# A change to a kernel

A Trainium2 kernel in raw Bass. Each change is traced through the code before it is run; then its result is given, and at the end why.

## The inputs

From the reference program:

~~~python
D_MODEL = 1024
BATCH = 1
SEQ = 1024
DEPTH = 1
DEC_BATCH = 8
DEC_SEQ = 4
PAST_LEN = 4096
PAGE_SIZE = 128
N_HEADS = 16
HEAD_DIM = 64
N_KV_HEADS = 4
GROUP = N_HEADS // N_KV_HEADS
WINDOW = 128
ATTN_BLOCK = 128
ROPE_THETA = 10000.0
Q_W = N_HEADS * HEAD_DIM
KV_W = N_KV_HEADS * HEAD_DIM
D_CONV = 1024
CONV_WIDTH = 3
PEER_HEADS = 8
N_KEYS = 128
N_EXPERTS = N_KEYS * N_KEYS
PEER_TOPK = 16
PEER_QDIM = 256
PEER_HALF = PEER_QDIM // 2
PEER_BLOCK = 128
IN_SIZES = (Q_W, KV_W, KV_W, D_CONV, D_CONV, D_CONV, D_MODEL, D_MODEL)
D_IN = Q_W + 2 * KV_W + 3 * D_CONV + 2 * D_MODEL
EPS = 1e-6
NEG = -1e30
kernel_name = 'hybrid_swa_shortconv_peer_adaln_step'
_drawn_inputs = setup_inputs
def setup_inputs(seed: int = 0) -> dict:
    key = jax.random.key(seed)
    ks = jax.random.split(key, 24)
    f = jnp.float32
    nrm = lambda k, shp, s: jax.random.normal(k, shp, f) * s
    return {
        'x_prompt': nrm(ks[0], (BATCH, SEQ, D_MODEL), 1.0),
        'x_sample': nrm(ks[1], (DEC_BATCH, DEC_SEQ, D_MODEL), 1.0),
        'c_prompt': nrm(ks[2], (BATCH, D_MODEL), 1.0),
        'c_sample': nrm(ks[3], (DEC_BATCH, D_MODEL), 1.0),
        'cache_win_k': nrm(ks[4], (DEPTH, DEC_BATCH, WINDOW, N_KV_HEADS, HEAD_DIM), 1.0),
        'cache_win_v': nrm(ks[5], (DEPTH, DEC_BATCH, WINDOW, N_KV_HEADS, HEAD_DIM), 1.0),
        'state_conv': nrm(ks[6], (DEPTH, DEC_BATCH, CONV_WIDTH - 1, D_CONV), 0.5),
        'w_ada': nrm(ks[7], (DEPTH, D_MODEL, 6 * D_MODEL), 0.5 * D_MODEL ** -0.5),
        'b_ada': nrm(ks[8], (DEPTH, 6 * D_MODEL), 0.01),
        'norm1': 1.0 + nrm(ks[9], (DEPTH, D_MODEL), 0.02),
        'w_in': nrm(ks[10], (DEPTH, D_MODEL, D_IN), D_MODEL ** -0.5),
        'q_norm': 1.0 + nrm(ks[11], (DEPTH, HEAD_DIM), 0.02),
        'k_norm': 1.0 + nrm(ks[12], (DEPTH, HEAD_DIM), 0.02),
        'attn_sinks': nrm(ks[13], (DEPTH, N_HEADS), 0.5),
        'conv_w': nrm(ks[14], (DEPTH, CONV_WIDTH, D_CONV), CONV_WIDTH ** -0.5),
        'w_attn_o': nrm(ks[15], (DEPTH, Q_W, D_MODEL), Q_W ** -0.5),
        'w_conv_o': nrm(ks[16], (DEPTH, D_CONV, D_MODEL), D_CONV ** -0.5),
        'w_out': nrm(ks[17], (DEPTH, D_MODEL, D_MODEL), D_MODEL ** -0.5),
        'norm2': 1.0 + nrm(ks[18], (DEPTH, D_MODEL), 0.02),
        'w_peer_q': nrm(ks[19], (DEPTH, D_MODEL, PEER_HEADS * PEER_QDIM), D_MODEL ** -0.5),
        'peer_sub_keys': nrm(ks[20], (DEPTH, PEER_HEADS, 2, N_KEYS, PEER_HALF), PEER_HALF ** -0.5),
        'peer_u': nrm(ks[21], (DEPTH, N_EXPERTS, D_MODEL), D_MODEL ** -0.5),
        'peer_v': nrm(ks[22], (DEPTH, N_EXPERTS, D_MODEL), PEER_HEADS ** -0.5),
    }
def setup_inputs(seed=0):
    import zlib
    import numpy as np
    out = dict(_drawn_inputs(seed))
    spreads = {}
    factors = {'b_ada': 3.142, 'q_norm': 8.0, 'k_norm': 3.129, 'attn_sinks': 64.0, 'norm2': 6.605}
    for name, (base, spread) in spreads.items():
        noise = np.random.default_rng([zlib.crc32(name.encode()), seed]).standard_normal(out[name].shape)
        drawn = base * np.exp(spread * noise) if base else spread * noise
        out[name] = __import__('jax').numpy.asarray(drawn.astype(out[name].dtype))
    for name, factor in factors.items():
        out[name] = (out[name] * factor).astype(out[name].dtype)
    return out
~~~

## The kernel

This version passes the check below. Parts that the changes do not touch are left out, as marked.

~~~python
from contextlib import ExitStack
import numpy as np
import concourse.bass as bass
from concourse import mybir
ALU = mybir.AluOpType
ACT = mybir.ActivationFunctionType
F32 = mybir.dt.float32
F32R = mybir.dt.float32r
U32 = mybir.dt.uint32
AX = mybir.AxisListType.X
P = 128
D = 1024
DK = D // P
SEQ = 1024
DEC_B, DEC_T = 8, 4
NS = DEC_B * DEC_T
T = SEQ + NS
NT = SEQ // P
PAST = 4096
NH, NKV, HD = 16, 4, 64
# ... lines 21 to 23 left out
KVW = NKV * HD
QKVW = NH * HD + 2 * KVW
QKW = NQK * HD
CB = T // 3
PH, TOPK, NKEYS, PHALF = 8, 16, 128, 128
# ... lines 29 to 32 left out
NMOD = 12
# ... lines 34 to 36 left out
def hold(eng, sem, value):
    eng.wait_ge(sem, value)
    if not isinstance(value, int):
        eng.nop(nofuse=True)
class Steps:
    def __init__(self, eng, sem, base=0, own=False):
        self.eng, self.sem, self.base, self.n, self.own = eng, sem, base, 0, own
# ... lines 44 to 51 left out
def bc(ap, shape):
    return ap.to_broadcast(shape)
def tile_cols(i):
    return bass.ds(i * P, P) if not isinstance(i, int) else slice(i * P, i * P + P)
def tile_rows(i, rows):
    if isinstance(i, int):
        return slice(i * P, i * P + rows)
    return bass.ds(i * P, rows)
class Memory:
    def __init__(self, nc, ctx):
        self.nc, self.ctx, self.nums = nc, ctx, []
    def sb(self, name, shape, dt=F32):
        return self.ctx.enter_context(self.nc.sbuf_tensor(name, shape, dt))
    def ps(self, name, shape):
        return self.ctx.enter_context(self.nc.psum_tensor(name, shape, F32))
    def sem(self, name):
        h = self.ctx.enter_context(self.nc.semaphore(name))
        self.nums.append(h.num)
        return h
class HighMemory(Memory):
    def __init__(self, nc, ctx, size):
        super().__init__(nc, ctx)
        self.at = HighMemory.END - size
    END = 229344
    def sb(self, name, shape, dt=F32):
        at = self.at
        size = 4
        for n in shape[1:]:
            size *= n
        self.at += -(-size // 32) * 32
        assert self.at <= HighMemory.END, (name, self.at)
        return self.nc.alloc_sbuf_tensor_at(name, shape, dt, offset=at)
# ... lines 84 to 86 left out
        NR = 1 + DEC_B
# ... lines 88 to 93 left out
        early, late = hT.rearrange("p k n -> p (k n)"), attnT.rearrange("p k n -> p (k n)")
# ... lines 95 to 101 left out
        c_loaded, rows_loaded, c_tanh, silu_ready = m.sem("c_loaded"), m.sem("rows_loaded"), m.sem("c_tanh"), m.sem("silu_ready")
# ... lines 103 to 173 left out
def qkv_stage(nc, d, ident, w_qkv, h_hi, h_lo, attnT, qk_s, v_s):
    R = GRP * DEC_T
# ... lines 176 to 188 left out
        half = m.sb("neg_half", [P, NQK])
        ss = m.sb("ss", [P, 1])
        rs = m.sb("rs", [P, 1])
# ... lines 192 to 211 left out
        psT = m.ps("psT_qkv", [P, 8, P])
# ... lines 213 to 233 left out
        def rows_of(n):
            return NS if n == 0 else P
# ... lines 236 to 248 left out
            def load_x(n):
                if n:
                    sp.wait_ge(h_step, n)
                sp.dma_start(x[0:rows_of(n), :], d["x"][dram_rows(n), :]).then_inc(x_loaded, 16)
# ... lines 253 to 579 left out
            def turn(srcs, use, rows=P):
                if use > 1:
                    pe.wait_ge(psT_free, use - 1)
                for j, src in enumerate(srcs):
                    mm = nc.tensor.transpose(psT[:, j, 0:rows], src, ident[0:rows, 0:rows])
                mm.then_inc(psT_full, 1)
# ... lines 586 to 613 left out
            def score(b):
                pe.wait_ge(k_moved, b + 1)
                pe.wait_ge(q_moved, NKV)
                if b:
                    pe.wait_ge(scores_moved, b)
                for g in range(NKV):
                    qs = qT_s[:, b, g].rearrange("p h t -> p (h t)")
                    nc.tensor.matmul(psS[0:R, g, 0:WIN], qs, kcT[:, g, :], start=True, stop=True)
                    mm = nc.tensor.matmul(psS[0:R, g, WIN:KN], qs, kn[:, g, b * DEC_T:(b + 1) * DEC_T], start=True, stop=True)
                mm.then_inc(scores, 1)
# ... lines 624 to 680 left out
        self.hi = [sb(f"w_hi{q}", [P, DK, P], F32R) for q in range(2)]
        self.lo = [sb(f"w_lo{q}", [P, DK, P], F32R) for q in range(2)]
# ... lines 683 to 685 left out
    def load(self, sp, n, q):
        if not (isinstance(n, int) and n < 2):
            sp.wait_ge(self.lo_ready, n - 1)
        sp.dma_start(self.raw[q][:], self.dram[n]).then_inc(self.loaded[q], 16)
# ... lines 690 to 698 left out
        passes = [(self.hi[q], hi), (self.hi[q], lo), (self.lo[q], hi)]
# ... lines 700 to 703 left out
def pairs(eng, body, chunks=DK):
# ... lines 705 to 711 left out
BLOCK_COLS = [slice(j * CB, (j + 1) * CB) for j in range(3)]
# ... lines 713 to 734 left out
        psT = m.ps("psT", [P, 8, P])
# ... lines 736 to 809 left out
            def score(i, g):
                if g or i:
                    pe.wait_ge(scores_moved, NKV * i + g)
                if g == 0:
                    pe.wait_ge(qk_loaded, 32 + 48 * i)
                for a in range(GRP // 2):
                    for b in range(2):
                        half = slice(b * HD, (b + 1) * HD)
                        mm = nc.tensor.matmul(psS[:, 2 * b + a, :], qT[half, 2 * g + a, :], kband[half, g, :, :].rearrange("p b n -> p (b n)"), start=True, stop=True)
                mm.then_inc(scores, 1)
# ... lines 820 to 1029 left out
class LateMods:
    FIRST = 4
    NR = 1 + DEC_B
# ... lines 1033 to 1038 left out
        self.rows = [m.sb(f"mod_rows{b}", [self.NR, 512]) for b in range(2)]
# ... lines 1040 to 1043 left out
        self.stored = [m.sem(f"late_stored{b}") for b in range(2)]
# ... lines 1045 to 1054 left out
    def load_bias(self, sp, c):
# ... lines 1056 to 1058 left out
        sp.dma_start(self.bias[:], self.d["b_ada"][n * 512:(n + 1) * 512].partition_broadcast(self.NR)).then_inc(self.bias_loaded, 16)
    def store(self, sp, c):
        n = self.FIRST + c
        if self.scaled(c):
            sp.wait_ge(self.rows_ready, n - 7)
        sp.wait_ge(self.added, c + 1)
        sp.dma_start(self.d["modrows"][:, n * 512:(n + 1) * 512], self.rows[c % 2][:]).then_inc(self.stored[c % 2], 16)
    def scaled(self, c):
        return self.FIRST + c in (8, 9)
    def products(self, pe, c):
        if c == 0:
            pe.wait_ge(self.small_loaded, 48)
# ... lines 1071 to 1082 left out
    def move_parts(self, act, c):
# ... lines 1084 to 1086 left out
        self.nc.scalar.activation(self.parts[:], self.acc[:], ACT.Copy).then_inc(self.parts_ready, 1)
    def add_bias(self, dve, c):
        dve.wait_ge(self.summed, c + 1)
        dve.wait_ge(self.bias_loaded, 16 * (c + 1))
        if c >= 2:
            dve.wait_ge(self.stored[c % 2], 16 * (c // 2))
        rows = self.rows[c % 2]
        self.nc.vector.tensor_tensor(rows[:], self.total[0:self.NR, :], self.bias[:], ALU.add).then_inc(self.added, 1)
        if self.scaled(c):
            at = (self.FIRST + c - 8) * 512
            dve.wait_ge(self.added, c + 1)
            self.nc.vector.scalar_tensor_tensor(rows[:], rows[:], 1.0, self.norm[:, at:at + 512], ALU.add, ALU.mult).then_inc(self.rows_ready, 1)
def merge_stage(nc, d, full, hi, lo, w, w_out):
    with ExitStack() as ctx:
# ... lines 1101 to 1112 stand in the diff
        @block.sync
        def _(sp):
            for g in range(2):
                sp.dma_start(th[g][:], d["gates"][g, 0]).then_inc(gate_loaded[g], 16)
            late.load_small(sp)
            late.load_w(sp, 0)
            late.load_bias(sp, 0)
            for c in range(DK):
                if c + 1 < DK:
# ... lines 1122 to 1124 left out
                    late.load_w(sp, c + 1)
                    w.load(sp, CONV_UNITS + 2 * c + 3, 1)
                else:
                    sp.wait_ge(w.block_done, done(c, 0, 2))
                    sp.dma_start(w_out, d["w_out"]).then_inc(d["w_out_loaded"], 16)
# ... lines 1130 to 1139 stand in the diff
        @block.tensor
        def _(pe):
            for c in range(DK):
                for p in range(MERGE_PARTS):
                    pe.wait_ge(w.lo_ready, CONV_UNITS + 2 * c + p + 1)
# ... lines 1145 to 1154 left out
        def _(act):
# ... lines 1156 to 1158 left out
            def turn(c, i, p):
                n = CONV_UNITS + 2 * c + p + 1
                w.split_hi(nc, act, n, 1 - p, (CONV_UNITS // 2) + c + p)
            for c in range(DK):
                for p in range(MERGE_PARTS):
                    if c == 0:
                        split(p)
# ... lines 1166 to 1171 stand in the diff
                for j in range(3):
                    dve.wait_ge(src_hi[p], j + 1)
                    cols = BLOCK_COLS[j]
                    nc.vector.tensor_tensor(lo[p][:, :, cols], full[p][:, :, cols], hi[p][:, :, cols].bitcast(F32), ALU.subtract).then_inc(src_lo[p], 1)
            def chunk(c, b, i, first=False, last=False):
# ... lines 1177 to 1184 left out
                for j in range(3):
                    cols = BLOCK_COLS[j]
# ... lines 1187 to 1191 left out
                for j in range(3):
                    cols = BLOCK_COLS[j]
                    dve.wait_ge(w.block_done, done(c, 1, j))
# ... lines 1195 to 1200 stand in the diff
EIGHTS = slice(0, 8), slice(8, 16)
class TopK:
    TOP = 19
    UNITS = PH * (NT + 1)
    def __init__(self, nc, m, d, ident, w):
        self.nc, self.ident, self.w = nc, ident, w
        self.keys = m.sb("sub_keys", [P, 2 * PH, NKEYS])
        self.h2T = m.sb("h2T_now", [P, DK, P])
# ... lines 1209 to 1215 left out
        self.top = m.sb("top_scores", [P, 2, TOPK])
        self.topi = m.sb("top_keys", [P, 2, TOPK], U32)
        self.topf = m.sb("top_keys_f", [P, 2, TOPK])
        self.cand = m.sb("pair_scores", [P, TOPK, TOPK])
        self.cand2 = m.sb("pair_scores_rest", [P, TOPK * TOPK])
        self.cs = m.sb("best_scores", [P, TOPK])
        self.ci = m.sb("best_pairs", [P, TOPK], U32)
# ... lines 1223 to 1228 left out
        bank_q = m.ps("ps_query", [P, 4, P])
        self.psq, self.psT = bank_q[:, 0:2, :].rearrange("p a n -> p (a n)"), bank_q[:, 2:4, :]
# ... lines 1231 to 1236 stand in the diff
        self.x_turned, self.idsT_ready, self.gatesT_ready = m.sem("x_turned"), m.sem("idsT_ready"), m.sem("gatesT_ready")
    @staticmethod
    def rows_of(k):
        return NS if k >= PH * NT else P
    def load_small(self, sp, d):
# ... lines 1242 to 1255 stand in the diff
            mm = self.nc.tensor.matmul(self.psq[r, :], self.h2T[:, c, r], self.w[:, c, h * 2 * PHALF:(h + 1) * 2 * PHALF], start=(c == 0), stop=(c == DK - 1))
        if part == 3:
            mm.then_inc(self.q_mult, 1)
    def turn_query(self, pe, k):
        r = slice(0, self.rows_of(k))
# ... lines 1261 to 1264 left out
    def score(self, pe, k):
        r = slice(0, self.rows_of(k))
        h = k % PH
        pe.wait_ge(self.qT_moved, k + 1)
        if k:
            pe.wait_ge(self.keys_moved, k)
        if k > PH:
            pe.wait_ge(self.gatesT_ready, (k - 1) // PH)
        elif k == PH:
            pe.wait_ge(self.gatesT_ready, 1)
        for p in range(2):
            mm = self.nc.tensor.matmul(self.pss[r, p, :], self.qT[:, p, r], self.keys[:, 2 * h + p, :], start=True, stop=True)
        mm.then_inc(self.key_mult, 1)
    def turn_ids(self, pe, t):
# ... lines 1279 to 1284 left out
        self.nc.tensor.transpose(self.psX[:, 0, r], self.idf[r, :], self.ident[r, r])
        self.nc.tensor.transpose(self.psX[:, 1, r], self.gates[r, :], self.ident[r, r]).then_inc(self.x_turned, 1)
    def move(self, act, dst, src, full, count, sem):
        act.wait_ge(full, count)
        self.nc.scalar.activation(dst, src, ACT.Copy).then_inc(sem, 1)
# ... lines 1290 to 1301 stand in the diff
        self.nc.scalar.activation(self.ex[r, :], self.cs[r, :], ACT.Exp, bias=self.nmax[r, :], accum_out=self.esum[r, :]).then_inc(self.exp_done, 1)
    def move_turned(self, act, t, quads_done):
        cols = slice(0, NS if t == NT else P)
# ... lines 1305 to 1309 left out
    def best_keys(self, dve, k, half):
        r = slice(0, self.rows_of(k))
        st = Steps(dve, self.top_step, base=self.TOP * k + 4 * half)
        if half == 0:
            dve.wait_ge(self.keys_moved, k + 1)
            for p in range(2):
                st.did(self.nc.vector.max(self.top[r, p, EIGHTS[0]], self.sc[r, p, :]))
            st.wait()
        st.did(self.nc.vector.max_index(self.topi[r, half, EIGHTS[0]], self.top[r, half, EIGHTS[0]], self.sc[r, half, :]))
        st.did(self.nc.vector.match_replace(self.sc2[r, half, :], self.top[r, half, EIGHTS[0]], self.sc[r, half, :], -3.0e38))
        if half == 1:
            st.wait()
            for p in range(2):
                st.did(self.nc.vector.max(self.top[r, p, EIGHTS[1]], self.sc2[r, p, :]))
    def pair_scores(self, dve, k, half):
        rows = self.rows_of(k)
# ... lines 1326 to 1337 left out
    def best_pairs(self, dve, k, half):
# ... lines 1339 to 1353 left out
    def ids_and_gates(self, dve, k, half):
        t, h = divmod(k, PH)
        rows = self.rows_of(k)
        r = slice(0, rows)
        cols = slice(h * TOPK, (h + 1) * TOPK)
# ... lines 1359 to 1365 left out
        else:
# ... lines 1367 to 1371 left out
            self.nc.vector.scalar_tensor_tensor(self.idf[r, cols], self.picked[r, 0, :], float(NKEYS), self.picked[r, 1, :], ALU.mult, ALU.add).then_inc(self.ids_ready, 1)
            dve.wait_ge(self.exp_done, k + 1)
# ... lines 1374 to 1558 stand in the diff
        R = 11
        G = 4
        KT = TopK.UNITS
        QT = P // G
        NQ = QT * NT + NS // G
        AHEAD = 6
        LEAD = 3
        ring = [m.sb(f"rows{r}", [P, 2 * D]) for r in range(R)]
        h2 = [m.sb(f"h2_now{b}", [P, D]) for b in range(2)]
        gt2, x1 = (m.sb(n, [P, D]) for n in ("gt2", "x1_now"))
# ... lines 1569 to 1581 left out
        gt2_loaded, one_step = s("gt2_loaded"), s("one_step")
        landed = [s(f"rows_landed{r}") for r in range(R)]
# ... lines 1584 to 1593 left out
        def unit_at(q):
            k, part = divmod(q + AHEAD, 4)
# ... lines 1596 to 1601 left out
        def _(sp):
            def load_h2(t):
# ... lines 1604 to 1607 left out
                    sp.dma_start(h2[b][:, 0:HALF], d["h2"][tile_rows(t, P), 0:HALF]).then_inc(h2_loaded[b], 16)
                    for c in range(2):
                        sp.dma_start(h2[b][c * 64:c * 64 + 64, HALF:D], d["h2"][t * P + (1 - c) * 64:t * P + (1 - c) * 64 + 64, HALF:D]).then_inc(h2_loaded[b], 16)
                else:
                    for j in range(G):
                        for c in range(2):
                            at, src = NS * ((j + 2 * c) % G), SEQ + 8 * j
# ... lines 1615 to 1617 left out
                    sp.dma_start(x1[:], d["x1"][tile_rows(t, P), :]).then_inc(x1_loaded, 16)
# ... lines 1619 to 1634 left out
            for t in range(NT):
                if t:
                    load_h2(t + 1)
                    store_y(t - 1)
                if t + 2 <= NT:
                    top.load_h2T(sp, d, t + 2)
            store_y(NT - 1)
            for q in range(DEC_B):
                at = NS * (q // 2) + DEC_T * (q % 2)
                sp.dma_start(gt2[at:at + DEC_T, :],
                             d["modrows"][1 + q:2 + q, 5 * D:6 * D].partition_broadcast(DEC_T).rearrange("p a n -> p (a n)")).then_inc(gt2_loaded, 16)
            store_y(NT)
            sp.wait_ge(y_stored, 16 * (NT + G))
        @block.gpsimd
        def _(pool):
            nc.gpsimd.memset(one[:], 0.0).then_inc(one_step, 1)
            hold(pool, one_step, 1)
# ... lines 1652 to 1666 left out
        def _(act):
# ... lines 1668 to 1673 left out
            def topk(q):
                k, part = unit_at(q)
# ... lines 1676 to 1679 left out
                k, part = unit_at(q - 1)
# ... lines 1681 to 1745 left out
        def _(dve):
# ... lines 1747 to 1756 left out
            def gelu_end(q):
# ... lines 1758 to 1766 left out
                col = q % QT
                nc.vector.tensor_tensor(spread[q % 4][:], bc(coef[:].unsqueeze(2), [P, G, NS]),
                                        bc(one[:, NS - 1 - col:2 * NS - 1 - col].unsqueeze(1), [P, G, NS]), ALU.mult).then_inc(spread_ready, 1)
            def topk(q, half):
                k, part = unit_at(q - 1)
                if first <= k < KT:
                    (top.best_keys, top.pair_scores, top.best_pairs, top.ids_and_gates)[part](dve, k, half)
            def finish(t):
                dve.wait_ge(gt2_loaded, 16 * (1 + DEC_B) if t == NT else 16)
                dve.wait_ge(quads_done, QT * t + (NS // G if t == NT else QT))
                dve.wait_ge(x1_loaded, 16 * (t + 1) if t < NT else 16 * (NT + G))
                nc.vector.tensor_tensor(acc[:], acc[:], gt2[:], ALU.mult).then_inc(y_step, 1)
                dve.wait_ge(y_step, t + 1)
                nc.vector.tensor_tensor(x1[:], acc[:], x1[:], ALU.add).then_inc(y_ready, 1)
# ... lines 1781 to 1797 left out
def build(nc, ins, outs):
    d = dict(ins)
    d.update(outs)
    def scratch(name, shape):
        return nc.dram_tensor(name, shape, F32, kind="Internal").ap()
    d["modrows"] = scratch("modrows", (1 + DEC_B, NMOD * 512))
# ... lines 1804 to 1810 stand in the diff
    d["v_rows"] = scratch("v_rows", (NT, P, KVW))
    d["h2T"] = scratch("h2T_d", (NT + 1, P, DK * P))
    with ExitStack() as whole:
        def sb(ctx, name, shape):
            return ctx.enter_context(nc.sbuf_tensor(name, shape, F32))
        def sem(name):
            return whole.enter_context(nc.semaphore(name))
        def over(name, offset, shape, dt):
            return nc.alloc_sbuf_tensor_at(name, shape, dt, offset=offset)[:]
        ident = sb(whole, "ident", [P, P])
# ... lines 1821 to 1823 left out
        w_pq = wide[:].rearrange("p a n -> p (a n)")[:, 0:DK * PH * 2 * PHALF].rearrange("p (k n) -> p k n", k=DK)
        for name in ("ident_loaded", "w_out_loaded", "w_peer_loaded"):
            d[name] = sem(name)
        d["w_qkv_loaded"] = [sem(f"w_qkv_loaded{c}") for c in range(3)]
# ... lines 1828 to 1834 stand in the diff
                w_qkv = sb(c3, "w_qkv", [P, DK, QKVW])
                over_sems = mods_stage(nc, d, ident, hT, attnT, w_qkv)
                qk_s, v_s = sb(c3, "qk_s", [NS, QKW]), sb(c3, "v_s", [NS, KVW])
                over_sems += qkv_stage(nc, d, ident, w_qkv, hi_part, h_lo, attnT, qk_s, v_s)
            with ExitStack() as c4:
                w = Weights(d, lambda name, shape, dt: c4.enter_context(nc.sbuf_tensor(name, shape, dt)), sem)
                y_at = nc.sbuf_base
                yT = sb(c4, "yT", [P, DK, T])[:]
# ... lines 1843 to 1850 stand in the diff
    inv = (10000.0 ** (-np.arange(half, dtype=np.float32) / np.float32(half)).astype(np.float64)).astype(np.float32)
    pos = np.concatenate([np.arange(SEQ), np.tile(PAST + np.arange(DEC_T), DEC_B)]).astype(np.float32)
# ... lines 1853 to 1859 left out
    return dict(ident=np.eye(P, dtype=np.float32), cos=np.concatenate([cos, cos], 1), sin=np.concatenate([-sin, sin], 1),
                mask=masks, mask_s=mask_s, fold=np.tile(np.eye(NS, dtype=np.float32), (P // NS, 1)), iota=np.arange(TOPK, dtype=np.float32))
# ... lines 1862 to 1865 left out
def _layout(a):
    w_in = a["w_in"][0]
    at = np.cumsum([0, NH * HD, KVW, KVW, D, D, D, D, D])
    part = lambda n: w_in[:, at[n]:at[n + 1]]
    c_all = np.concatenate([a["c_prompt"], a["c_sample"]])
    units = lambda *ws: np.stack([_by_columns(w) for w in ws], axis=1).reshape(-1, P, DK, P)
    return dict(
# ... lines 1873 to 1886 left out
        w_out=_chunks(a["w_out"][0]),
        w_pq=_chunks(a["w_peer_q"][0]),
# ... lines 1889 to 1912 left out
~~~

## The check

Each version is built for the chip and then run in the instruction-level simulator with its race detector on. The run must end, and the outputs must be finite and agree with the reference within bounds. A version can fail by a data race, a semaphore race, a deadlock, NaN or inf, wrong values, a read of memory that it has not written, or a refusal by the build. The simulator fills memory that was never written with NaN and refuses most reads of bytes that still belong to an earlier tile.

## Change 1, to the kernel above

~~~diff
--- before.py
+++ after.py
@@ -1101,12 +1101,14 @@
         m = Memory(nc, ctx)
         th = [m.sb(f"gate{g}", [P, T]) for g in range(2)]
         out = [m.sb(f"merged{b}", [P, T]) for b in range(2)]
+        out_hi = m.sb("merged_hi", [P, T], F32R)
         banks = [[m.ps(f"merge_bank{p}{j}", [P, 512]) for j in range(3)] for p in range(2)]
         late = LateMods(nc, m, d)
         s = m.sem
         src_hi, src_lo = [s(f"src_hi{p}") for p in range(2)], [s(f"src_lo{p}") for p in range(2)]
         gated = [s(f"gated{p}") for p in range(2)]
         gate_loaded, merged, merged_stored = [s(f"gate_loaded{g}") for g in range(2)], s("merged"), [s(f"merged_stored{b}") for b in range(2)]
+        hi_made, lo_made, hi_stored = s("merged_hi_made"), s("merged_lo_made"), s("merged_hi_stored")
         block = ctx.enter_context(nc.Block())
         def done(c, p, j):
             return 3 * (CONV_UNITS + MERGE_PARTS * c + p) + j + 1
@@ -1130,10 +1132,14 @@
                 sp.wait_ge(merged, 3 * (c + 1))
                 if c + 1 < DK:
                     sp.dma_start(th[1][:], d["gates"][1, c + 1]).then_inc(gate_loaded[1], 16)
-                sp.dma_start(d["mergedT"][:, c, :], out[c % 2][:]).then_inc(merged_stored[c % 2], 16)
+                sp.wait_ge(hi_made, 3 * (c + 1))
+                sp.dma_start(d["mergedT_hi"][:, c, :], out_hi[:].bitcast(F32)).then_inc(hi_stored, 16)
+                sp.wait_ge(lo_made, 3 * (c + 1))
+                sp.dma_start(d["mergedT_lo"][:, c, :], out[c % 2][:]).then_inc(merged_stored[c % 2], 16)
                 late.store(sp, c)
                 if c + 1 < DK:
                     late.load_bias(sp, c + 1)
+            sp.wait_ge(hi_stored, 16 * DK)
             for b in range(2):
                 sp.wait_ge(merged_stored[b], 16 * DK // 2)
                 sp.wait_ge(late.stored[b], 16 * DK // 2)
@@ -1166,6 +1172,12 @@
                     if 2 * c + p + 1 < 2 * DK:
                         turn(c, c, p)
                 late.move_parts(act, c)
+                if c:
+                    act.wait_ge(hi_stored, 16 * c)
+                    act.wait_ge(lo_made, 3 * c)
+                for j in range(3):
+                    act.wait_ge(merged, 3 * c + j + 1)
+                    nc.scalar.activation(out_hi[:, BLOCK_COLS[j]], out[c % 2][:, BLOCK_COLS[j]], ACT.Copy).then_inc(hi_made, 1)
         @block.vector
         def _(dve):
             def split(p):
@@ -1195,6 +1207,10 @@
                     nc.vector.scalar_tensor_tensor(th[1][:, cols], th[1][:, cols], 1.0, banks[1][j][:, 0:CB], ALU.add, ALU.mult).then_inc(gated[1], 1)
                     dve.wait_ge(gated[1], 3 * c + j + 1)
                     nc.vector.tensor_tensor(out[b][:, cols], out[b][:, cols], th[1][:, cols], ALU.add).then_inc(merged, 1)
+                for j in range(3):
+                    cols = BLOCK_COLS[j]
+                    dve.wait_ge(hi_made, 3 * c + j + 1)
+                    nc.vector.tensor_tensor(out[b][:, cols].bitcast(F32R), out[b][:, cols], out_hi[:, cols].bitcast(F32), ALU.subtract).then_inc(lo_made, 1)
             for c in range(DK):
                 chunk(c, c % 2, c // 2, first=(c == 0), last=(c == DK - 1))
                 late.add_bias(dve, c)
@@ -1231,6 +1247,7 @@
         bank_s = m.ps("ps_scores", [P, 4, P])
         self.pss, self.psX = bank_s[:, 0:2, :], bank_s[:, 2:4, :]
         self.w_loaded, self.small_loaded, self.h2T_loaded = d["w_peer_loaded"], m.sem("small3_loaded"), m.sem("h2T_loaded")
+        self.first_h2T = m.sem("first_h2T")
         self.q_mult, self.q_moved, self.q_turned, self.qT_moved = m.sem("q_mult"), m.sem("q_moved3"), m.sem("q_turned3"), m.sem("qT_moved")
         self.key_mult, self.keys_moved, self.top_step, self.pick_step = m.sem("key_mult"), m.sem("keys_moved"), m.sem("top_step"), m.sem("pick_step")
         self.softmax_in, self.exp_done, self.ids_ready, self.gates_ready = m.sem("softmax_in"), m.sem("exp_done"), m.sem("ids_ready"), m.sem("gates_ready")
@@ -1242,14 +1259,16 @@
         sp.dma_start(self.iota[:], d["iota"].partition_broadcast(P)).then_inc(self.small_loaded, 16)
         sp.dma_start(self.keys[:], d["subkT"]).then_inc(self.small_loaded, 16)
     def load_h2T(self, sp, d, t):
-        if t:
-            sp.wait_ge(self.q_mult, PH * t)
+        sp.wait_ge(self.q_mult, PH * t)
         sp.dma_start(self.h2T[:].rearrange("p k n -> p (k n)"), d["h2T"][t]).then_inc(self.h2T_loaded, 16)
     def query(self, pe, k, part):
         r = slice(0, self.rows_of(k))
         h = k % PH
         if h == 0 and part == 0:
-            pe.wait_ge(self.h2T_loaded, 16 * (k // PH + 1))
+            if k == 0:
+                pe.wait_ge(self.first_h2T, 1)
+            else:
+                pe.wait_ge(self.h2T_loaded, 16 * (k // PH))
         if k and part == 0:
             pe.wait_ge(self.qT_moved, k)
         for c in (2 * part, 2 * part + 1):
@@ -1290,12 +1309,17 @@
     def move_query(self, act, k):
         r = slice(0, self.rows_of(k))
         self.move(act, self.q_sb[r, :], self.psq[r, :], self.q_mult, k + 1, self.q_moved)
-    def move_scores(self, act, k):
+    def move_qT(self, act, k):
         r = slice(0, self.rows_of(k))
         self.move(act, self.qT[:, :, r], self.psT[:, :, r], self.q_turned, k + 1, self.qT_moved)
+    def move_key_scores(self, act, k):
+        r = slice(0, self.rows_of(k))
         if k:
             act.wait_ge(self.top_step, self.TOP * k)
         self.move(act, self.sc[r], self.pss[r], self.key_mult, k + 1, self.keys_moved)
+    def move_scores(self, act, k):
+        self.move_qT(act, k)
+        self.move_key_scores(act, k)
     def softmax_of(self, act, k):
         r = slice(0, self.rows_of(k))
         act.wait_ge(self.softmax_in, k + 1)
@@ -1374,185 +1398,239 @@
             pk.did(self.nc.vector.reciprocal(self.rsum[r, :], self.esum[r, :]))
             pk.wait()
             self.nc.vector.tensor_scalar(self.gates[r, cols], self.ex[r, :], self.rsum[r, :], 0.5, ALU.mult, ALU.mult).then_inc(self.gates_ready, 1)
-def residual_stage(nc, d, ident, w, w_pq, top, units):
+def residual_stage(nc, d, ident, w, w_lo, w_pq, top):
+    FIRST_UNIT = 4
+    SLOTS_R = 2 * (NT + 1)
     with ExitStack() as ctx:
         m = Memory(nc, ctx)
         rows_of = {n: m.sb(n, [P, D]) for n in ("gt1", "g2", "sh2")}
-        sample_rows = {n: m.sb(f"{n}_s", [NS, D]) for n in ("gt1", "g2", "sh2")}
-        mT = [m.sb(f"mT{b}", [P, DK, P]) for b in range(2)]
-        x = [m.sb(f"xr{b}", [P, D]) for b in range(2)]
+        w_hi = m.sb("w_out_hi", [P, DK, D], F32R)
+        m_hi = [m.sb(f"mT_hi{b}", [P, DK, P], F32R) for b in range(2)]
+        m_lo = [m.sb(f"mT_lo{b}", [P, DK, P], F32R) for b in range(2)]
         x1 = [m.sb(f"x1{b}", [P, D]) for b in range(2)]
+        gated = m.sb("gated_y", [P, D])
         h2 = [m.sb(f"h2{b}", [P, D]) for b in range(2)]
-        h2T = [m.sb(f"h2T{b}", [P, DK, P]) for b in range(2)]
+        h2T = m.sb("h2T", [P, DK, P])
         ss = m.sb("ss2", [P, 1])
         rs = m.sb("rs2", [P, 1])
         half = m.sb("neg_half2", [P, 1])
         psY = [m.ps(f"psY{b}", [P, D]) for b in range(2)]
         psT = m.ps("psT2", [P, DK, P])
         s = m.sem
-        rows_loaded, sample_rows_loaded, mT_loaded = s("rows2_loaded"), s("sample_rows_loaded"), [s(f"mT_loaded{b}") for b in range(2)]
+        rows_loaded, sample_gt1_loaded, sample_rows_loaded, mT_loaded = s("rows2_loaded"), s("sample_gt1_loaded"), s("sample_rows_loaded"), [s(f"mT_loaded{b}") for b in range(2)]
         in_loaded = [s(f"in_loaded{b}") for b in range(2)]
-        half_set, y_mult, x1_step, x1_ready, x1_squared = s("half_set"), s("y_mult"), s("x1_step"), s("x1_ready"), s("x1_squared")
+        half_set, w_hi_made, w_lo_made = s("half_set"), s("w_out_hi_made"), s("w_out_lo_made")
+        y_mult, x1_step, x1_ready, x1_squared = s("y_mult"), s("x1_step"), s("x1_ready"), s("x1_squared")
         rms_step, rms, h2_step, h2_ready, turned, h2T_ready = s("rms2_step"), s("rms2"), s("h2_step"), s("h2_ready"), s("turned"), s("h2T_ready")
-        out_stored = [s(f"out_stored{b}") for b in range(2)]
+        x1_stored, h2_stored, h2T_stored = [s(f"x1_stored{b}") for b in range(2)], [s(f"h2_stored{b}") for b in range(2)], s("h2T_stored")
         block = ctx.enter_context(nc.Block())
-        def tiles(eng, body):
-            for i in range(NT + 1):
-                body(i, i % 2, NS if i == NT else P, i // 2)
-        early = lambda i, n: i < n
-        def unit_of(i):
-            return i - 3 if 0 <= i - 3 < units else None
+        def rows_in(i):
+            return NS if i == NT else P
+        def unit_of(j):
+            return j - FIRST_UNIT if 0 <= j - FIRST_UNIT < PH else None
+        def turned_in(j):
+            i, c = divmod(j, 2)
+            if j == 2:
+                return 0
+            return i - 1 if c == 1 and i >= 2 else None
         @block.sync
         def _(sp):
-            def load(i, b, rows):
-                if not early(i, 2):
+            def load_m(i):
+                b, rows = i % 2, rows_in(i)
+                if i >= 2:
                     sp.wait_ge(y_mult, i - 1)
                 cols = slice(SEQ, T) if rows == NS else tile_cols(i)
-                sp.dma_start(mT[b][:, :, 0:rows], d["mergedT"][:, :, cols]).then_inc(mT_loaded[b], 16)
-                if not early(i, 2):
-                    sp.wait_ge(x1_ready, i - 1)
-                sp.dma_start(x[b][0:rows, :], d["x"][tile_rows(i, rows), :]).then_inc(in_loaded[b], 16)
-            def store(i, b, rows):
+                sp.dma_start(m_hi[b][:, :, 0:rows].bitcast(F32), d["mergedT_hi"][:, :, cols]).then_inc(mT_loaded[b], 16)
+                sp.dma_start(m_lo[b][:, :, 0:rows].bitcast(F32), d["mergedT_lo"][:, :, cols]).then_inc(mT_loaded[b], 16)
+            def load_x(i):
+                b, rows = i % 2, rows_in(i)
+                if i >= 2:
+                    sp.wait_ge(h2_ready, i - 1)
+                    sp.wait_ge(x1_stored[b], 16 * (i // 2))
+                sp.dma_start(x1[b][0:rows, :], d["x"][tile_rows(i, rows), :]).then_inc(in_loaded[b], 16)
+            def store_x1(i):
+                sp.wait_ge(x1_ready, i + 1)
+                sp.dma_start(d["x1"][tile_rows(i, rows_in(i)), :], x1[i % 2][0:rows_in(i), :]).then_inc(x1_stored[i % 2], 16)
+            def store_h2(i):
+                sp.wait_ge(h2_ready, i + 1)
+                sp.dma_start(d["h2"][tile_rows(i, rows_in(i)), :], h2[i % 2][0:rows_in(i), :]).then_inc(h2_stored[i % 2], 16)
+            def store_h2T(i):
                 sp.wait_ge(h2T_ready, i + 1)
-                sp.dma_start(d["x1"][tile_rows(i, rows), :], x1[b][0:rows, :]).then_inc(out_stored[b], 16)
-                sp.dma_start(d["h2"][tile_rows(i, rows), :], h2[b][0:rows, :]).then_inc(out_stored[b], 16)
-                sp.dma_start(d["h2T"][i], h2T[b][:].rearrange("p k n -> p (k n)")).then_inc(out_stored[b], 16)
-            load(0, 0, P)
-            load(1, 1, P)
+                sp.dma_start(d["h2T"][i], h2T[:].rearrange("p k n -> p (k n)")).then_inc(h2T_stored, 16)
+            load_m(0)
+            load_m(1)
+            load_x(0)
             for n, col in (("gt1", 2), ("g2", 4), ("sh2", 3)):
                 sp.dma_start(rows_of[n][:], d["modrows"][0:1, col * D:(col + 1) * D].partition_broadcast(P).rearrange("p a n -> p (a n)")).then_inc(rows_loaded, 16)
+            load_x(1)
             top.load_small(sp, d)
             sp.dma_start(w_pq, d["w_pq"]).then_inc(d["w_peer_loaded"], 16)
-            for n, col in (("gt1", 2), ("g2", 4), ("sh2", 3)):
-                for q in range(DEC_B):
-                    sp.dma_start(sample_rows[n][q * DEC_T:(q + 1) * DEC_T, :],
-                                 d["modrows"][1 + q:2 + q, col * D:(col + 1) * D].partition_broadcast(DEC_T).rearrange("p a n -> p (a n)")).then_inc(sample_rows_loaded, 16)
-            for i in range(NT - 2):
-                load(i + 2, i % 2, P)
-                store(i, i % 2, P)
-                if i == 0:
-                    sp.wait_ge(out_stored[0], 48)
-                    top.load_h2T(sp, d, 0)
-            load(NT, 0, NS)
-            store(NT - 2, 0, P)
-            store(NT - 1, 1, P)
-            store(NT, 0, NS)
+            def load_sample_rows(name, col, landed):
+                sp.dma_start(rows_of[name][0:NS, :].rearrange("(b t) n -> b t n", t=DEC_T),
+                             bc(d["modrows"][1:1 + DEC_B, col * D:(col + 1) * D].unsqueeze(1), [DEC_B, DEC_T, D])).then_inc(landed, 16)
+            for i in range(NT + 1):
+                if i + 2 <= NT:
+                    load_m(i + 2)
+                if i >= 1:
+                    store_h2T(i - 1)
+                if i == NT - 1:
+                    sp.wait_ge(x1_step, NT)
+                    load_sample_rows("gt1", 2, sample_gt1_loaded)
+                store_x1(i)
+                store_h2(i)
+                if i == NT - 1:
+                    for name, col in (("g2", 4), ("sh2", 3)):
+                        load_sample_rows(name, col, sample_rows_loaded)
+                if i + 2 <= NT:
+                    load_x(i + 2)
+            store_h2T(NT)
+            sp.wait_ge(h2T_stored, 16 * (NT + 1))
             top.load_h2T(sp, d, 1)
-            sp.wait_ge(out_stored[0], 48 * (NT // 2 + 1))
-            sp.wait_ge(out_stored[1], 48 * (NT // 2))
+            for b in range(2):
+                sp.wait_ge(x1_stored[b], 16 * ((NT + 2 - b) // 2))
+                sp.wait_ge(h2_stored[b], 16 * ((NT + 2 - b) // 2))
         @block.tensor
         def _(pe):
-            pe.wait_ge(d["w_out_loaded"], 16)
             pe.wait_ge(half_set, 1)
-            def mult(i, b, rows, k, c):
+            def mult(i, c):
+                b, rows = i % 2, rows_in(i)
+                cols = slice(c * 512, (c + 1) * 512)
                 if c == 0:
-                    pe.wait_ge(mT_loaded[b], 16 * (k + 1))
-                    if not early(i, 2):
-                        pe.wait_ge(x1_ready, i - 1)
-                for kk in range(DK):
-                    mm = nc.tensor.matmul(psY[b][0:rows, c * 512:(c + 1) * 512], mT[b][:, kk, 0:rows], w[:, kk, c * 512:(c + 1) * 512],
-                                          start=(kk == 0), stop=(kk == DK - 1))
+                    pe.wait_ge(mT_loaded[b], 32 * (i // 2 + 1))
+                    if i >= 2:
+                        pe.wait_ge(x1_step, i - 1)
+                for k in range(DK):
+                    if i == 0:
+                        pe.wait_ge(w_lo_made, DK * c + k + 1)
+                    passes = (m_hi[b], w_hi), (m_lo[b], w_hi), (m_hi[b], w_lo)
+                    for n, (mm_of, w_of) in enumerate(passes):
+                        mm = nc.tensor.matmul(psY[b][0:rows, cols], mm_of[:, k, 0:rows], w_of[:, k, cols],
+                                              start=(k == 0 and n == 0), stop=(k == DK - 1 and n == 2))
                 if c == 1:
                     mm.then_inc(y_mult, 1)
-            def turn(i, b, rows):
+            def turn(i):
+                b, rows = i % 2, rows_in(i)
                 pe.wait_ge(h2_ready, i + 1)
-                if not early(i, 1):
+                if i:
                     pe.wait_ge(h2T_ready, i)
                 for kk in range(DK):
                     mm = nc.tensor.transpose(psT[:, kk, 0:rows], h2[b][0:rows, kk * P:(kk + 1) * P], ident[0:rows, 0:rows])
                 mm.then_inc(turned, 1)
-            for i in range(NT + 3):
-                u, rows = unit_of(i), NS if i == NT else P
+            for j in range(SLOTS_R):
+                u, u_next = unit_of(j), unit_of(j + 1)
                 if u is not None:
                     top.turn_query(pe, u)
-                if i <= NT:
-                    mult(i, i % 2, rows, i // 2, 0)
-                if u is not None:
-                    top.score(pe, u)
-                if i <= NT:
-                    mult(i, i % 2, rows, i // 2, 1)
-                if unit_of(i + 1) is not None:
+                mult(j // 2, j % 2)
+                if u_next is not None:
                     if u is None:
                         pe.wait_ge(top.w_loaded, 16)
                         pe.wait_ge(top.small_loaded, 32)
                     for part in range(4):
-                        top.query(pe, i - 2, part)
-                if 1 <= i <= NT + 1:
-                    turn(i - 1, (i - 1) % 2, NS if i - 1 == NT else P)
+                        top.query(pe, u_next, part)
+                if u is not None:
+                    top.score(pe, u)
+                if turned_in(j) is not None:
+                    turn(turned_in(j))
+            turn(NT)
         @block.scalar
         def _(act):
-            def square_x1(i, b, rows):
+            act.wait_ge(d["w_out_loaded"], 16)
+            for c in range(2):
+                for k in range(DK):
+                    cols = slice(c * 512, (c + 1) * 512)
+                    nc.scalar.activation(w_hi[:, k, cols], w[:, k, cols], ACT.Copy).then_inc(w_hi_made, 1)
+            def square_x1(i):
+                b, r = i % 2, slice(0, rows_in(i))
                 act.wait_ge(x1_ready, i + 1)
                 if i:
                     act.wait_ge(rms_step, i)
-                nc.scalar.activation(h2[b][0:rows, :], x1[b][0:rows, :], ACT.Square, accum_out=ss[0:rows, :]).then_inc(x1_squared, 1)
-            def move_h2T(i, b, rows):
+                if i >= 2:
+                    act.wait_ge(h2_stored[b], 16 * (i // 2))
+                    act.wait_ge(turned, i - 1)
+                nc.scalar.activation(h2[b][r, :], x1[b][r, :], ACT.Square, accum_out=ss[r, :]).then_inc(x1_squared, 1)
+            def move_h2T(i):
+                rows = rows_in(i)
                 act.wait_ge(turned, i + 1)
-                if not early(i, 2):
-                    act.wait_ge(out_stored[b], 48 * (i // 2))
-                nc.scalar.activation(h2T[b][:, :, 0:rows], psT[:, :, 0:rows], ACT.Copy).then_inc(h2T_ready, 1)
-            for i in range(NT + 3):
-                u = unit_of(i)
+                if i == 0:
+                    nc.scalar.activation(top.h2T[:], psT[:], ACT.Copy).then_inc(top.first_h2T, 1)
+                else:
+                    act.wait_ge(h2T_stored, 16 * i)
+                nc.scalar.activation(h2T[:, :, 0:rows], psT[:, :, 0:rows], ACT.Copy).then_inc(h2T_ready, 1)
+            for j in range(SLOTS_R):
+                i, c = divmod(j, 2)
+                u, u_before, u_next = unit_of(j), unit_of(j - 1), unit_of(j + 1)
                 if u is not None:
-                    top.move_scores(act, u)
-                if i <= NT:
-                    square_x1(i, i % 2, NS if i == NT else P)
-                if unit_of(i + 1) is not None:
-                    top.move_query(act, i - 2)
-                if 1 <= i <= NT + 1:
-                    move_h2T(i - 1, (i - 1) % 2, NS if i - 1 == NT else P)
+                    top.move_qT(act, u)
+                if c == 0 and i:
+                    square_x1(i - 1)
+                if u_before is not None:
+                    top.softmax_of(act, u_before)
+                if u_next is not None:
+                    top.move_query(act, u_next)
                 if u is not None:
-                    top.softmax_of(act, u)
+                    top.move_key_scores(act, u)
+                if turned_in(j) is not None:
+                    move_h2T(turned_in(j))
+            square_x1(NT)
+            move_h2T(NT)
         @block.gpsimd
         def _(pool):
             nc.gpsimd.memset(half[:], -0.5).then_inc(half_set, 1)
             hold(pool, half_set, 1)
-            def body(i, b, rows, k):
+            for i in range(NT + 1):
+                rows = rows_in(i)
                 hold(pool, x1_squared, i + 1)
-                if not early(i, 1):
-                    hold(pool, h2_ready, i)
+                if i:
+                    hold(pool, h2_step, i)
                 nc.gpsimd.tensor_scalar(rs[0:rows, :], ss[0:rows, :], 1.0 / D, EPS, ALU.mult, ALU.add).then_inc(rms_step, 1)
                 hold(pool, rms_step, i + 1)
                 nc.gpsimd.tensor_tensor(rs[0:rows, :], rs[0:rows, :], half[0:rows, :], ALU.pow).then_inc(rms, 1)
-            tiles(pool, body)
         @block.vector
         def _(dve):
+            for c in range(2):
+                for k in range(DK):
+                    cols = slice(c * 512, (c + 1) * 512)
+                    dve.wait_ge(w_hi_made, DK * c + k + 1)
+                    nc.vector.tensor_tensor(w_lo[:, k, cols], w[:, k, cols], w_hi[:, k, cols].bitcast(F32), ALU.subtract).then_inc(w_lo_made, 1)
             dve.wait_ge(rows_loaded, 48)
-            def add_x(i, b, rows, k):
-                r = slice(0, rows)
+            def row_of(i, name):
+                return rows_of[name][0:rows_in(i), :]
+            def add_x(i):
+                b, r = i % 2, slice(0, rows_in(i))
                 dve.wait_ge(y_mult, i + 1)
-                dve.wait_ge(in_loaded[b], 16 * (k + 1))
-                row = sample_rows if rows == NS else rows_of
-                if rows == NS:
-                    dve.wait_ge(sample_rows_loaded, 48 * DEC_B)
-                if not early(i, 2):
-                    dve.wait_ge(out_stored[b], 48 * k)
-                nc.vector.scalar_tensor_tensor(x1[b][r, :], psY[b][r, :], 0.5, row["gt1"][r, :], ALU.mult, ALU.mult).then_inc(x1_step, 1)
+                dve.wait_ge(in_loaded[b], 16 * (i // 2 + 1))
+                if i == NT:
+                    dve.wait_ge(sample_gt1_loaded, 16)
+                if i:
+                    dve.wait_ge(x1_ready, i)
+                nc.vector.scalar_tensor_tensor(gated[r, :], psY[b][r, :], 0.5, row_of(i, "gt1"), ALU.mult, ALU.mult).then_inc(x1_step, 1)
                 dve.wait_ge(x1_step, i + 1)
-                nc.vector.tensor_tensor(x1[b][r, :], x1[b][r, :], x[b][r, :], ALU.add).then_inc(x1_ready, 1)
-            def make_h2(i, b, rows):
-                r = slice(0, rows)
-                row = sample_rows if rows == NS else rows_of
+                nc.vector.tensor_tensor(x1[b][r, :], gated[r, :], x1[b][r, :], ALU.add).then_inc(x1_ready, 1)
+            def make_h2(i):
+                b, r = i % 2, slice(0, rows_in(i))
                 dve.wait_ge(rms, i + 1)
-                nc.vector.scalar_tensor_tensor(h2[b][r, :], x1[b][r, :], rs[r, :], row["g2"][r, :], ALU.mult, ALU.mult).then_inc(h2_step, 1)
+                if i == NT:
+                    dve.wait_ge(sample_rows_loaded, 32)
+                nc.vector.scalar_tensor_tensor(h2[b][r, :], x1[b][r, :], rs[r, :], row_of(i, "g2"), ALU.mult, ALU.mult).then_inc(h2_step, 1)
                 dve.wait_ge(h2_step, i + 1)
-                nc.vector.tensor_tensor(h2[b][r, :], h2[b][r, :], row["sh2"][r, :], ALU.add).then_inc(h2_ready, 1)
-            for i in range(NT + 3):
-                u, rows = unit_of(i), NS if i == NT else P
-                if i <= NT:
-                    add_x(i, i % 2, rows, i // 2)
-                if u is not None:
-                    for half in range(2):
-                        top.best_keys(dve, u, half)
-                    for half in range(2):
-                        top.pair_scores(dve, u, half)
-                    for half in range(2):
-                        top.best_pairs(dve, u, half)
-                if i <= NT:
-                    make_h2(i, i % 2, rows)
-                if u is not None:
-                    for half in range(2):
-                        top.ids_and_gates(dve, u, half)
+                nc.vector.tensor_tensor(h2[b][r, :], h2[b][r, :], row_of(i, "sh2"), ALU.add).then_inc(h2_ready, 1)
+            def find_best(u):
+                for half_of in range(2):
+                    top.best_keys(dve, u, half_of)
+                for half_of in range(2):
+                    top.pair_scores(dve, u, half_of)
+                for half_of in range(2):
+                    top.best_pairs(dve, u, half_of)
+                for half_of in range(2):
+                    top.ids_and_gates(dve, u, half_of)
+            for j in range(SLOTS_R):
+                i, c = divmod(j, 2)
+                if c == 1:
+                    add_x(i)
+                if unit_of(j) is not None:
+                    find_best(unit_of(j))
+                if c == 1:
+                    make_h2(i)
 def peer_stage(nc, d, ident, top, first):
     with ExitStack() as ctx:
         m = Memory(nc, ctx)
@@ -1804,7 +1882,8 @@
     d["x1"] = scratch("x1_d", (T, D))
     d["h2"] = scratch("h2_d", (T, D))
     d["gates"] = scratch("gates_d", (2, DK, P, T))
-    d["mergedT"] = scratch("merged_d", (P, DK, T))
+    for part in ("hi", "lo"):
+        d[f"mergedT_{part}"] = scratch(f"merged_{part}_d", (P, DK, T))
     d["csil"] = scratch("csil_d", (P, DK * NS))
     d["qT_d"] = scratch("qT_d", (NT, P, DK * P))
     d["kT_d"] = scratch("kT_d", (NT, P, NKV * P))
@@ -1828,7 +1907,7 @@
         with ExitStack() as c2:
             spare_at = nc.sbuf_base
             hi_part = c2.enter_context(nc.sbuf_tensor("hi_part", [P, DK, T], F32R))[:]
-            w_out = over("w_out", spare_at, [P, DK, D], F32)
+            w_out, w_out_lo = over("w_out", spare_at, [P, DK, D], F32), over("w_out_lo", spare_at, [P, DK, D], F32R)
             h_lo = over("h_lo", wide_at, [P, DK, T], F32R)
             attn_lo = over("attn_lo", wide_at + 4 * DK * T, [P, DK, T], F32R)
             with ExitStack() as c3:
@@ -1843,8 +1922,8 @@
                 y_lo = over("y_lo", y_at, [P, DK, T], F32R)
                 attn_conv_stage(nc, d, ident, hi_part, h_lo, attnT, yT, w, over_sems)
                 merge_stage(nc, d, (attnT, yT), (hi_part, h_lo), (attn_lo, y_lo), w, w_out)
-            top = TopK(nc, HighMemory(nc, whole, 28 * 1024), d, ident, w_pq)
-            residual_stage(nc, d, ident, w_out, w_pq, top, PH)
+            top = TopK(nc, HighMemory(nc, whole, 24 * 1024), d, ident, w_pq)
+            residual_stage(nc, d, ident, w_out, w_out_lo, w_pq, top)
         peer_stage(nc, d, ident, top, PH)
 def _constants():
     half = HD // 2
~~~

### Trace

1. Hunks in order.
 - Merge allocation: adds `out_hi` (F32R, 4·1056 = 4224 B) and semaphores `hi_made`, `lo_made`, `hi_stored`.
 - Merge sync: two stores per chunk, to `mergedT_hi` and `mergedT_lo`.
 - Merge ACT and DVE: three copies into `out_hi`, then three in-place subtractions on `out[b]`.
 - TopK: adds `first_h2T`; `h2T_loaded` counts drop by one; `move_scores` is split in two.
 - Residual: 18 slots, F32R three-pass product, `w_hi`, `w_lo`, `gated`, x loaded into `x1`, one `h2T`, sample rows loaded over rows 0..31.
 - Build: `w_out_lo` at `spare_at`; HighMemory 28 to 24 KiB.

2. Merge, c=0. ACT waits `merged` 1, 2, 3 and writes `out_hi`. DVE waits `hi_made` 1, 2, 3, then writes `out[0]` in place, after ACT's read of the same columns. Sync waits `hi_made` 3, stores hi, waits `lo_made` 3, stores lo. For c=3, ACT first waits `hi_stored` 48 and `lo_made` 9, so both readers of `out_hi` are done. At c=7 the targets are 24. The end waits are `hi_stored` 128 and 64 on each `merged_stored[b]`. DVE's wait before reusing `out[b]` is on a left-out line; the lo store now carries that same semaphore.

3. Can ACT's new wait on `merged` stall its own suppliers? `turn` for units 2c+1 and 2c+2 and `move_parts(act, c)` precede the wait in ACT order. The second product of chunk c needs unit 2c+1, already split on ACT. `add_bias` follows the subtractions on DVE and needs parts already moved. Sync waits `lo_made` before `late.store`, and DVE makes lo before `add_bias`. No cycle shows; DVE's split lines inside `chunk` are left out.

4. `w_out` and `w_out_lo` share an address. ACT reads `w[:, k, cols]` for `w_hi`, then DVE waits `w_hi_made` DK*c+k+1 and overwrites exactly those elements with the difference. PE for i=0 waits `w_lo_made` 1..8, then 9..16. The removed PE wait on `w_out_loaded` is covered through ACT's wait at 16.

5. Space in residual: 12288 (rows) + 32768 + 16384 + 8192 + 4096 + 8192 + 4096 + 96 = 86112 B. The base below it and part of TopK's list are left out, so neither the total nor TopK's fit in 24576 B can be formed. PSUM: psY 4 banks, psT2 2, TopK 2, which makes eight.

6. First slots. j=0,1: tile 0 product, `y_mult` 1. DVE at j=1: `add_x(0)`, then `make_h2(0)`. ACT at j=2: `square_x1(0)`, whose Pool result frees `make_h2(0)`. PE at j=2: `turn(0)`; ACT copies psT into `top.h2T` and then into `h2T`. PE at j=3: `query(0)` waits `first_h2T` 1. PE's `turn(1)` waits `h2T_ready` 1, from the second copy; the Trainium skill gives ScalarE a strict FIFO queue, so the second copy's increment covers the first copy's read too. `turn(1)` at j=5 follows query 0 at j=3, which waited `first_h2T`; that orders the first copy too.

7. Middle slot j=5 (u=1). ACT: `move_qT(1)`, `softmax_of(0)`, `move_query(2)`, `move_key_scores(1)`, `move_h2T(1)`. DVE at j=4 holds in `ids_and_gates(0)` for `exp_done` 1, which ACT gives before waiting `top_step` 19. PE: `turn_query(1)`, `mult(2,1)`, query 2 (waits `qT_moved` 2), `score(1)`, `turn(1)` (`h2_ready` 2). DVE's `make_h2(1)` needs rms 2, from ACT's square at j=4. At j=6 the square of tile 2 needs `x1_ready` 3, which DVE gives before `find_best(1)`. No cycle.

8. Shared banks. psq and TopK's psT share a bank: query k waits `qT_moved` k before writing beside the read of psT. psY[b] is rewritten only after `x1_step` i-1, when the DVE read two tiles back is complete. psT2 is covered by `h2T_ready`.

9. Buffer reuse. `load_x(8)` waits `h2_ready` 7 and `x1_stored[0]` 64 (tiles 0, 2, 4, 6). `gated` at tile i waits `x1_ready` i, so its last reader is done. Square into h2[b] waits `h2_stored` 16·(i//2) and `turned` i-1: tile 7 needs 48 and 6. Pool rewrites `rs` after `h2_step` i; ACT rewrites `ss` after `rms_step` i. `h2T` for tile 8 waits 128, whose store sync issues at i=8. `mT_loaded` 32·(i//2+1) counts both halves, and the next load waits `y_mult`.

10. Sample rows. Sync at i=7 waits `x1_step` 8, then overwrites gt1 rows 0..31; tile 8 waits `sample_gt1_loaded` 16. g2 and sh2 are overwritten after `h2_ready` 8, and `make_h2(8)` waits 32. Those counts are right. The destination is `"(b t) n -> b t n"`, so dim 1 steps one partition. The Trainium skill's page "DMA: Bandwidth & Descriptors" says such an SBUF-side pattern builds and runs on the chip but takes the partition from dim 0 only. Read that way, t=1..3 of gt1 would land in whatever follows in the same partitions. The check is the simulator, though, and the SBUF page describes an access pattern's own flat indexing as moving to the next partition. Under flat indexing, b·4+t gives rows 0..31 exactly. Which one the simulator applies is not printed; this stays open.

11. Hand-off to the peer stage. `load_h2T(1)` waits `q_mult` 8, reached by unit 7's query at j=10, and `h2T_stored` 144. Unit 8 waits `h2T_loaded` 16·1, the only load so far. Load t=2 waits `q_mult` 16, so one count per load holds. Tile 8's unwritten `h2T` columns hold tile 7's values, not unwritten bytes. Unit 7's softmax is at j=12, inside the loop.

12. Operands. `m_hi` and `m_lo` are DMA'd F32 to F32 through `bitcast(F32)`, so there is no cast on the sync queue. The bytes were rounded by the writes to `out_hi` and to `out[b].bitcast(F32R)`. Whether the builder wants an F32R-typed producer is not stated. The three passes drop only lo·lo, so values stay close.

13. Weighing: every wait traced meets its count, and no cycle or unordered access is found. The riskiest new access is the sample-row DMA; its order is closed by `sp.wait_ge(x1_step, NT)`, but its partition pattern is legal only under flat indexing. The space total and the F32R load through DMA stay as smaller doubts. The forecast is a pass.

Verdict before the run: it passes the check (chance of passing: 63 in 100).

### Result

The version was refused by the build.

~~~text
AssertionError: Cannot rearrange SBTensorHandle or PSumTensorHandle across different partitions
  line 1926, in build: residual_stage(nc, d, ident, w_out, w_out_lo, w_pq, top)
  line 1436, in residual_stage: @block.sync
  line 1478, in _: load_sample_rows("gt1", 2, sample_gt1_loaded)
  line 1469, in load_sample_rows: sp.dma_start(rows_of[name][0:NS, :].rearrange("(b t) n -> b t n", t=DEC_T),
~~~

## Trying a fix

Step 10 left this pattern open: the message refuses the rearrange in `load_sample_rows`, line 1469, reached for "gt1" at line 1478, because `"(b t) n -> b t n"` splits partitions 0..31 into two dimensions. A repair needs DEC_B two-dimensional DMAs and waits scaled by DEC_B.

~~~diff
--- before.py
+++ after.py
@@ -1467,6 +1467,7 @@
             sp.dma_start(w_pq, d["w_pq"]).then_inc(d["w_peer_loaded"], 16)
             def load_sample_rows(name, col, landed):
-                sp.dma_start(rows_of[name][0:NS, :].rearrange("(b t) n -> b t n", t=DEC_T),
-                             bc(d["modrows"][1:1 + DEC_B, col * D:(col + 1) * D].unsqueeze(1), [DEC_B, DEC_T, D])).then_inc(landed, 16)
+                for q in range(DEC_B):
+                    sp.dma_start(rows_of[name][q * DEC_T:(q + 1) * DEC_T, :],
+                                 d["modrows"][1 + q:2 + q, col * D:(col + 1) * D].partition_broadcast(DEC_T).rearrange("p a n -> p (a n)")).then_inc(landed, 16)
             for i in range(NT + 1):
                 if i + 2 <= NT:
@@ -1601,5 +1602,5 @@
                 dve.wait_ge(in_loaded[b], 16 * (i // 2 + 1))
                 if i == NT:
-                    dve.wait_ge(sample_gt1_loaded, 16)
+                    dve.wait_ge(sample_gt1_loaded, 16 * DEC_B)
                 if i:
                     dve.wait_ge(x1_ready, i)
@@ -1611,5 +1612,5 @@
                 dve.wait_ge(rms, i + 1)
                 if i == NT:
-                    dve.wait_ge(sample_rows_loaded, 32)
+                    dve.wait_ge(sample_rows_loaded, 32 * DEC_B)
                 nc.vector.scalar_tensor_tensor(h2[b][r, :], x1[b][r, :], rs[r, :], row_of(i, "g2"), ALU.mult, ALU.mult).then_inc(h2_step, 1)
                 dve.wait_ge(h2_step, i + 1)
~~~

Each destination is now four consecutive partitions, and the source form is the one that the old sample loads used. The waits become 128 for gt1 and 256 for g2 and sh2, the full totals of their DMAs. No memory is added, and the waits before the overwrites stay. The refusal stopped the build in the sync block, so faults in later blocks, such as the F32R operands loaded by DMA, may still show. A pass is likelier than not. Chance of passing: 74 in 100.

The patched version passed the check.

The run confirms that the build accepts the patched loads and that the check passes with waits of 128 and 256; the patched version was not run on a chip. The patch cures the fault and gives up the merged load: three sample DMAs become 24. "A repair needs DEC_B two-dimensional DMAs" is too strong: one DMA from a DRAM tensor of 32 repeated rows would also keep dim 0 whole.

## Why change 1 failed

The deciding rule comes from the builder's assertion: a rearrange of an `SBTensorHandle` or `PSumTensorHandle`, such as this kernel's raw Bass tensors, may not go across different partitions. The SBUF and DMA pages of the Trainium skill likewise take the partitions from dim 0 alone. Before the change the removed loop kept to it: each load wrote `sample_rows[n][q * DEC_T:(q + 1) * DEC_T, :]`, four consecutive partitions in dim 0.

On a chip. The build refuses this version, so no program exists and nothing reaches a chip.

The trace in hindsight. Step 10 reached the right line. It wrote that dim 1 "steps one partition" and cited the DMA page's rule against such an SBUF-side pattern. It then set the rule aside, asking only how the simulator would address the bytes: "Under flat indexing, b·4+t gives rows 0..31 exactly." It rested on the page's words "builds and runs" and did not weigh a refusal by this builder. Its sentence "The check is the simulator, though" is false: the check first builds each version, and a refusal by the build fails it. So step 13's "legal only under flat indexing" is false too, since the build refuses the view however its bytes would be addressed.

The printed code held a hint: the removed loop loaded one group at a time, and every printed on-chip rearrange that stays keeps `p` as the leading dim.

Step 13 named this DMA as the riskiest access and still forecast a pass. Its other doubts, space and F32R loads, did not stop the build, and the patched version passed with both left as they were.

To carry over. When a change rearranges an on-chip tensor, for instance to merge several per-group DMAs into one, check that the new view keeps all its partitions in dim 0; a rearrange that splits the partition dim was refused here. For a DMA, put the split on the DRAM side, or keep one DMA per group and count each in the wait.
